# A change to a kernel

A Trainium2 kernel in raw Bass. Each change is traced through the code before it is run; then its result is given, and at the end why.

## The inputs

From the reference program:

~~~python
D_MODEL = 1024
BATCH = 1
SEQ = 512
DEPTH = 2
HEAD_DIM = 64
GM_GROUPS = 4
GM_CHUNK = 128
GM_WIDTH = GM_GROUPS * HEAD_DIM
DA_HEADS = 4
DA_QK_DIM = HEAD_DIM // 2
DA_V_DIM = HEAD_DIM
DA_QK_WIDTH = DA_HEADS * 2 * DA_QK_DIM
DA_WIDTH = DA_HEADS * DA_V_DIM
NSA_HEADS = 8
NSA_KV_GROUPS = 2
NSA_WIDTH = NSA_HEADS * HEAD_DIM
NSA_KV_WIDTH = NSA_KV_GROUPS * HEAD_DIM
CMP_LEN = 32
CMP_STRIDE = 16
CMP_HIDDEN = 256
SLC_LEN = 64
SLC_TOPK = 16
WIN = 512
FORCE_BONUS = 1000.0
Q_BLOCK = 128
SLC_Q_BLOCK = 64
D_FF = 2816
ROPE_THETA = 10000.0
EPS = 1e-6
N_MOD = 9
D_MIX = GM_WIDTH + DA_WIDTH + NSA_WIDTH
IN_WIDTHS = (GM_WIDTH, GM_WIDTH,
             DA_QK_WIDTH, DA_QK_WIDTH, DA_WIDTH,
             NSA_WIDTH, NSA_KV_WIDTH, NSA_KV_WIDTH, NSA_KV_WIDTH,
             NSA_KV_WIDTH, NSA_KV_WIDTH, NSA_KV_WIDTH, 3 * NSA_HEADS)
D_IN = 2 * GM_WIDTH + 2 * DA_QK_WIDTH + DA_WIDTH + NSA_WIDTH + 6 * NSA_KV_WIDTH + 3 * NSA_HEADS
DEPTH_2 = 1
D_MIX_2 = D_MODEL
def setup_inputs(seed=0):
    out = dict(first_inputs(seed))
    for name, value in second_inputs(seed + 1).items():
        if name != "x":
            out[name + "_2"] = value
    return out
def setup_inputs(seed=0):
    import zlib
    import numpy as np
    out = dict(_drawn_inputs(seed))
    spreads = {}
    factors = {'gm_ln_g': 5.217, 'da_lambda': 8.0, 'da_sub_g': 4.984, 'nsa_cmp_pe': 28.253}
    for name, (base, spread) in spreads.items():
        noise = np.random.default_rng([zlib.crc32(name.encode()), seed]).standard_normal(out[name].shape)
        drawn = base * np.exp(spread * noise) if base else spread * noise
        out[name] = __import__('jax').numpy.asarray(drawn.astype(out[name].dtype))
    for name, factor in factors.items():
        out[name] = (out[name] * factor).astype(out[name].dtype)
    return out
~~~

## The kernel

This version passes the check below. Parts that the changes do not touch are left out, as marked.

~~~python
import math
from contextlib import ExitStack
import numpy as np
import concourse.bass as bass
from concourse import mybir
F32 = mybir.dt.float32
U32 = mybir.dt.uint32
F32R = mybir.dt.float32r
BF16 = mybir.dt.bfloat16
ALU = mybir.AluOpType
ACT = mybir.ActivationFunctionType
X = mybir.AxisListType.X
P = 128
D = 1024
S = 512
L = 2
KD = D // P
# ... lines 18 to 30 left out
C_IDENT, C_ONES, C_BLK, C_MASK, C_ROTD, C_ROTN = 0, 128, 256, 384, 512, 640
# ... lines 32 to 74 left out
        self.before, self.now = None, None
# ... lines 76 to 85 left out
        self.before = self.now
def modulate(nc, T, link, n):
    c = slice(24 * n, 24 * n + 16)
    link(nc.vector.tensor_tensor(T.mod[:, c], T.raw[:, c], T.par[:, P_BADA + 24 * n:P_BADA + 24 * n + 16], ALU.add))
    link(nc.vector.scalar_tensor_tensor(T.gain[:, 8 * n:8 * n + 8], T.mod[:, 24 * n + 8:24 * n + 16], 1.0,
                                        T.par[:, P_NG + 8 * n:P_NG + 8 * n + 8], ALU.add, ALU.mult))
def modulate_gate(nc, T, link, n):
    c = slice(24 * n + 16, 24 * n + 24)
    link(nc.vector.tensor_tensor(T.mod[:, c], T.raw[:, c], T.par[:, P_BADA + 24 * n + 16:P_BADA + 24 * n + 24], ALU.add))
    if n != 1:
        link(nc.vector.tensor_scalar(T.mod[:, c], T.mod[:, c], 0.5, None, ALU.mult))
def mod_dot(nc, T, dve, M, row, prod, out, d):
    dve.wait_ge(M["m_dot"], d + 1)
    nc.vector.tensor_tensor_reduce(prod, row, T.crow[:, :], 1.0, 0.0, ALU.mult, ALU.add, out).then_inc(M["m_dot"], 1)
TRIO = 3
GROUP = 4
# ... lines 102 to 108 stand in the diff
    turned = (ps[:, TRIO], psD[:, 0])
    part = T.eps[:, 13:14]
    with nc.Block() as block:
        @block.sync
        def _(sp):
            def group(g, q):
                sp.dma_start(wide[g][:, 2 * q:2 * q + 2], T.d["adaw"][g, :, 2 * q:2 * q + 2]).then_inc(M["m_wide"][4 * g + q], 16)
            def row(k):
                sp.dma_start(wrow[:, 8 + k], T.d["ada"][0, 4 + k // 2][:, k % 2]).then_inc(M["m_row"][k], 16)
            def weights(n):
# ... lines 119 to 129 stand in the diff
            row(0)
            weights(1)
            sp.dma_start(T.par[:, 0:P_LNG], T.d["par"][0][:, 0:P_LNG]).then_inc(M["lc_par"], 16)
            weights(2)
            row(1)
            row(2)
            for q in range(4):
                group(1, q)
            for k in range(3, KD):
                row(k)
            weights(3)
# ... lines 141 to 155 stand in the diff
                act.wait_ge(M["lc_x"][k // 4], 16)
                if k >= 3:
                    act.wait_ge(M["n_acc"], k - 2)
                nc.scalar.activation(sq[:, k % 2] if k else acc[:, :], T.xT[:, k], ACT.Square).then_inc(M["n_sq"], 1)
            def flat_line(g):
                act.wait_ge(M["m_line"], g + 1)
                nc.scalar.activation(line[:, g], psD[:, g], ACT.Copy).then_inc(M["m_flat"], 1)
            def round_weights(n):
                act.wait_ge(M["w_in"][n], 16)
                nc.scalar.activation(T.whi[:, n], raws[n], ACT.Copy).then_inc(M["w_hi"], 1)
            def high(k):
                act.wait_ge(M["m_shift"], k // GROUP + 1)
                act.wait_ge(M["n_xr"], k + 1)
                act.wait_ge(M["n_gain"], k + 1)
                nc.scalar.activation(hh[:, k], xr[:, k], ACT.Identity, scale=gain[:, k:k + 1],
                                     bias=shift[:, k:k + 1]).then_inc(M["n_hi"], 1)
                if k >= 2:
                    act.wait_ge(M["n_lo"], k - 1)
                nc.scalar.activation(v[:, k % 2], xr[:, k], ACT.Identity, scale=gain[:, k:k + 1],
                                     bias=shift[:, k:k + 1]).then_inc(M["n_v"], 1)
            for k in range(KD):
# ... lines 177 to 191 stand in the diff
        @block.tensor
        def _(pe):
            def dots(g):
                for c in range(KD):
                    pe.wait_ge(M["m_wide"][4 * g + c // 2], 16)
                    at = 32 * (c % 4)
                    mm = nc.tensor.matmul(psD[at:at + 32, g], T.ccol[:, c:c + 1].to_broadcast([P, 32]), wide[g][:, c],
                                          start=c < 4, stop=c >= 4, skip_group_check=True)
                mm.then_inc(M["m_line"], 1)
            def turn(g):
                pe.wait_ge(M["m_flat"], g + 1)
                for k in range(GROUP):
                    mm = nc.tensor.matmul(turned[g][:, k:k + 1], line[:, g, k * P:(k + 1) * P], part, start=True, stop=True,
                                          skip_group_check=True)
                mm.then_inc(M["m_turn"], 1)
            def trio(k):
                w = slice(k * P, (k + 1) * P)
                pe.wait_ge(M["n_hi"], k + 1)
# ... lines 210 to 222 stand in the diff
            spread(nc, T, pe, M["n_rstd"], T.psN).then_inc(M["n_rstd"], 1)
            pe.wait_ge(M["lc_silu"], 1)
            dots(0)
            turn(0)
            keep_busy(nc, T, pe, psE, 2)
            for n in range(TRIO - 1):
                pe.wait_ge(M["w_lo"], n + 1)
# ... lines 230 to 236 stand in the diff
        def _(dve):
            link = Chain(dve, M["m_ch"])
            link.add(nc.vector.memset(T.eps[:, 0:1], EPS))
            link.add(nc.vector.memset(T.eps[:, 1:2], LN_EPS))
            link.add(nc.vector.memset(part, 1.0 / 32))
            link(nc.vector.memset(T.zero[:, :], 0.0))
            def dot(k):
                dve.wait_ge(M["m_row"][k], 16)
                mod_dot(nc, T, dve, M, wrow[:, 8 + k], prod, T.raw[:, KD + k:KD + k + 1], k)
            def moved(g):
                c = slice(GROUP * g, GROUP * g + GROUP)
                dve.wait_ge(M["m_turn"], g + 1)
                nc.vector.tensor_tensor(shift[:, c], turned[g][:, 0:GROUP], T.par[:, P_BADA + GROUP * g:P_BADA + GROUP * g + GROUP],
                                        ALU.add).then_inc(M["m_shift"], 1)
            def slope(k):
                dve.wait_ge(M["m_dot"], k + 2)
                nc.vector.scalar_tensor_tensor(gain[:, k:k + 1], T.raw[:, KD + k:KD + k + 1], T.par[:, P_NG + k:P_NG + k + 1],
                                               above[:, k:k + 1], ALU.mult, ALU.add).then_inc(M["n_gain"], 1)
            def scaled(k):
                nc.vector.tensor_tensor(xr[:, k], T.xT[:, k], T.psN[:, :], ALU.mult).then_inc(M["n_xr"], 1)
            def low(k):
                dve.wait_ge(M["n_v"], k + 1)
                nc.vector.tensor_tensor(hl[:, k], v[:, k % 2], hh[:, k].bitcast(F32), ALU.subtract).then_inc(M["n_lo"], 1)
            def rest(n):
                dve.wait_ge(M["w_hi"], n + 1)
                nc.vector.tensor_tensor(T.wlo[:, n], raws[n], T.whi[:, n].bitcast(F32), ALU.subtract).then_inc(M["w_lo"], 1)
            for k in range(1, KD):
                dve.wait_ge(M["n_sq"], k + 1)
# ... lines 265 to 267 left out
            dve.wait_ge(M["n_root"], 1)
            invert(nc, T, M["n_rstd"])
            dve.wait_ge(M["lc_silu"], 2)
            dve.sem_inc(M["m_dot"], 1)
            dve.wait_ge(M["n_rstd"], 2)
# ... lines 273 to 285 left out
            for k in range(1, KD):
                dot(k)
                slope(k)
                if k == GROUP:
# ... lines 290 to 296 left out
S_SEMS = "w_in*2 w_hi w_lo w_mm "
Q_SEMS = "n_sq n_acc n_sum n_root n_rstd "
class Stream:
    def __init__(self, nc, T, M, first):
        self.nc, self.T, self.M, self.first = nc, T, M, first
    def ahead(self, sp=None, act=None, pool=None, pe=None):
        if sp is not None:
            for j in range(2):
                sp.sem_inc(self.M["w_in"][j], 32)
        if act is not None:
            act.sem_inc(self.M["w_hi"], 3)
        if pool is not None:
            pool.sem_inc(self.M["w_lo"], 5)
        if pe is not None:
            pe.sem_inc(self.M["w_mm"], 4)
    def load(self, sp, i, j):
        sp.wait_ge(self.M["w_lo"], i * 4 + j + 1)
        sp.dma_start(self.T.wraw[:, j % 2], self.T.d["wts"][self.first + i * 4 + j]).then_inc(self.M["w_in"][j % 2], 16)
    def landed(self, sp, n):
        sp.wait_ge(self.M["w_in"][n % 2], 16 * (n // 2) + 16)
    def round(self, act, i, j):
        act.wait_ge(self.M["w_in"][j % 2], i * 32 + 16 * (j // 2) + 16)
        act.wait_ge(self.M["w_mm"], i * 4 + j + 1)
        self.nc.scalar.activation(self.T.whi[:, j % 4], self.T.wraw[:, j % 2], ACT.Copy).then_inc(self.M["w_hi"], 1)
    def rest(self, pool, i, j):
        pool.wait_ge(self.M["w_hi"], i * 4 + j + 1)
        self.nc.gpsimd.tensor_tensor(self.T.wlo[:, j % 4], self.T.wraw[:, j % 2], self.T.whi[:, j % 4].bitcast(F32),
                                     ALU.subtract).then_inc(self.M["w_lo"], 1)
# ... lines 325 to 330 left out
    def slices(self, pe, i, j, out, xh, xl, k0, kt, first, last, x_split):
        pe.wait_ge(self.M["w_lo"], i * 4 + j + 3)
# ... lines 333 to 340 left out
    def pair(self, pe, out, xh, xl, x_hi, x_lo, n=0, done=0, order=range(KD)):
        pe.wait_ge(self.M["w_lo"], n + 4)
# ... lines 343 to 354 left out
def keep_busy(nc, T, pe, out, n, width=S):
    for _ in range(n):
        nc.tensor.matmul(out[:, 0:width], T.const[:, C_IDENT:C_IDENT + P], T.const[:, 0:width], start=True, stop=True,
                         skip_group_check=True)
HALVES = (slice(0, S // 2), slice(S // 2, S))
class Sums:
    def __init__(self, nc, T, M, acc, sq, ps):
        self.nc, self.T, self.M, self.acc, self.sq, self.ps = nc, T, M, acc, sq, ps
    def square(self, act, o, done):
# ... lines 364 to 367 left out
        if o < KD - 1:
            self.nc.scalar.activation(out, self.T.xT[:, o], ACT.Square).then_inc(self.M["n_sq"], 1)
            return
        for a, t in enumerate(HALVES):
            act.wait_ge(done, o + 1 + a)
            self.nc.scalar.activation(out[:, t], self.T.xT[:, o, t], ACT.Square).then_inc(self.M["n_sq"], 1)
    def add(self, pool, o):
        pool.wait_ge(self.M["n_sq"], o + 1)
# ... lines 376 to 378 left out
    def total(self, pe, spare):
        pe.wait_ge(self.M["n_acc"], KD - 2)
        token_sums(self.nc, self.T, self.ps, self.acc, True, False)
        for a in range(2):
            pe.wait_ge(self.M["n_sq"], KD + a)
            mm = token_sums(self.nc, self.T, self.ps, self.sq[:, (KD - 1) % 2], False, a == 1, range(2 * a, 2 * a + 2))
        mm.then_inc(self.M["n_sum"], 1)
    def root(self, act):
        act.wait_ge(self.M["n_sum"], 1)
        self.nc.scalar.activation(self.T.root[:, :], self.ps[:, 0:TT], ACT.Sqrt, bias=self.T.eps[:, 0:1]).then_inc(self.M["n_root"], 1)
    def rstd(self, dve):
        dve.wait_ge(self.M["n_root"], 1)
        invert(self.nc, self.T, self.M["n_rstd"])
    def spread(self, pe):
        spread(self.nc, self.T, pe, self.M["n_rstd"], self.T.psN)
def token_sums(nc, T, out, x, first, last, tiles=range(TT)):
    for t in tiles:
        mm = nc.tensor.matmul(out[:, t:t + 1], x[:, t * P:(t + 1) * P], T.const[:, C_ONES:C_ONES + 1],
                              start=first and t == 0, stop=last and t == TT - 1, skip_group_check=True)
# ... lines 398 to 400 left out
def spread(nc, T, pe, sem, out):
    pe.wait_ge(sem, 1)
    for t in range(TT):
        mm = nc.tensor.matmul(out[:, t * P:(t + 1) * P], T.inv[:, t:t + 1].to_broadcast([P, P]), T.const[:, C_IDENT:C_IDENT + P],
                              start=True, stop=True, skip_group_check=True)
    return mm
N_SEMS = "n_u n_hi n_lo "
def norm_split(nc, T, M, u, hi, lo, gain, shift, act=None, dve=None):
    slots = u.shape[1]
    for k in range(KD + 1):
        if act is not None and k < KD:
            act.wait_ge(M["n_u"], k + 1)
            nc.scalar.activation(hi[:, k], u[:, k % slots], ACT.Identity, bias=shift[:, k:k + 1]).then_inc(M["n_hi"], 1)
        if dve is not None:
            if k < KD:
                if slots == 2 and k >= 2:
                    dve.wait_ge(M["n_lo"], k - 1)
                nc.vector.scalar_tensor_tensor(u[:, k % slots], T.xT[:, k], gain[:, k:k + 1], T.psN[:, :],
                                               ALU.mult, ALU.mult).then_inc(M["n_u"], 1)
            if k:
                dve.wait_ge(M["n_hi"], k)
                nc.vector.scalar_tensor_tensor(lo[:, k - 1], u[:, (k - 1) % slots], shift[:, k - 1:k],
                                               hi[:, k - 1].bitcast(F32), ALU.add,
                                               ALU.subtract).then_inc(M["n_lo"], 1)
# ... lines 425 to 432 left out
def ffn(nc, T, layer, which):
# ... lines 434 to 445 left out
    with ExitStack() as ctx:
        sb = lambda n, s, t=F32: ctx.enter_context(nc.sbuf_tensor(n + T.tag + str(which), s, t))
        with ExitStack() as c2:
            wrow0 = c2.enter_context(nc.sbuf_tensor("m0_wrow" + T.tag + str(which), [P, 16, D], F32))
# ... lines 450 to 454 left out
        with ExitStack() as c2:
            erow = c2.enter_context(nc.sbuf_tensor("m_erow" + T.tag + str(which), [P, 2, 2, D], F32))
            eprod = c2.enter_context(nc.sbuf_tensor("m_eprod" + T.tag + str(which), [P, D], F32))
        with ExitStack() as c2:
            own = [c2.enter_context(nc.sbuf_tensor("m0_" + n + T.tag + str(which), s, F32))
                   for n, s in (("third", [P, D]), ("fourth", [P, D]), ("sq", [P, 2, S]), ("line", [P, 2, S]), ("acc", [P, S]))]
        with ExitStack() as c2:
            psE = c2.enter_context(nc.psum_tensor("m0_psE" + T.tag + str(which), [P, S], F32))
        c3 = ctx.enter_context(ExitStack())
        c3.enter_context(nc.sbuf_tensor("f_hold" + T.tag + str(which), [P, 2 * (KF - KL), S], F32R))
# ... lines 465 to 468 left out
        with ExitStack() as c2:
            c2.enter_context(nc.sbuf_tensor("m0_hold" + T.tag + str(which), [P, KD, S], F32))
# ... lines 471 to 474 left out
        wrow = sb("m_wrow", [P, 3, 2, D])
        prod = sb("m_prod", [P, D])
        ps = ctx.enter_context(nc.psum_tensor("f_ps" + T.tag + str(which), [P, 4, S], F32))
        psD = ctx.enter_context(nc.psum_tensor("f_psD" + T.tag + str(which), [P, 2, S], F32))
        if begun:
            first_products(nc, T, wrow0, own, xr0, hh, hl, sg, a32[:, :, :].rearrange("p a t -> p (a t)"), ps, psD, psE)
        M = T.sems.take(nc, f"ffn{which}", FFN_SEMS)
# ... lines 482 to 484 left out
        with nc.Block() as block:
            @block.sync
            def _(sp):
                T.sems.zero_before(sp)
                W.ahead(sp=sp)
                if begun:
                    for j in range(2):
                        sp.sem_inc(M["w_in"][j], 16)
# ... lines 493 to 528 left out
            def _(pool):
                W.ahead(pool=pool)
                if begun:
                    pool.sem_inc(M["w_lo"], 1)
# ... lines 533 to 544 left out
            def _(act):
                W.ahead(act=act)
                if begun:
                    act.sem_inc(M["w_hi"], 1)
                else:
                    norm_split(*norm, act=act)
                def silu(i, g):
                    act.wait_ge(M["w_mm"], i * 4 + 2 * g + 5)
                    act.wait_ge(M["f_prod"], i * 2 + g + 1)
                    nc.scalar.activation(sg[:, g], ps[:, 2 * g], ACT.Silu).then_inc(M["f_silu"], 1)
# ... lines 555 to 575 left out
            def _(pe):
# ... lines 577 to 579 left out
                else:
                    keep_busy(nc, T, pe, ps[:, 3], 2)
                    W.pair(pe, ps, hh, hl, M["n_hi"], M["n_lo"])
                for j in (3,) if begun else (2, 3):
                    W.times(pe, 0, j, ps[:, j], hh, hl)
                with pe.Fori(1, KF // 2) as i:
                    for j in range(4):
                        pe.wait_ge(M["f_prod"], i * 2 + j // 2 + 1)
                        W.times(pe, i, j, ps[:, j], hh, hl)
# ... lines 589 to 598 left out
                keep_busy(nc, T, pe, psD[:, 0], 4, P)
                Q.spread(pe)
            @block.vector
            def _(dve):
# ... lines 603 to 606 left out
                def gated(i, g, hi, lo):
                    dve.wait_ge(M["f_silu"], i * 2 + g + 1)
                    dve.wait_ge(M["w_mm"], i * 4 + 2 * g + 6)
                    nc.vector.tensor_tensor(a32[:, g], sg[:, g], ps[:, 2 * g + 1], ALU.mult).then_inc(M["f_prod"], 1)
# ... lines 611 to 642 left out
                for o in range(KD):
# ... lines 644 to 649 left out
                    if o == 2 and not which:
                        dve.wait_ge(M["f_exp"], 1)
                        link(nc.vector.tensor_tensor(lt[:, 2:3], lt[:, 0:1], lt[:, 1:2], ALU.subtract))
                        link(nc.vector.tensor_tensor(T.lam[:, 0:1], lt[:, 2:3],
                                                     T.const[:, C_LAM + 2 * layer:C_LAM + 2 * layer + 1], ALU.add))
                        link(nc.vector.tensor_tensor(T.lam[:, 1:2], T.par[:, P_SUBG:P_SUBG + 1],
                                                     T.const[:, C_LAM + 2 * layer + 1:C_LAM + 2 * layer + 2], ALU.mult))
# ... lines 657 to 673 left out
def proj_mix(nc, T, layer):
    with ExitStack() as ctx:
        M = T.sems.take(nc, "proj_mix", N_SEMS + S_SEMS + "p_rope p_wt p_hi p_lo p_tmm p_tout z_act z_dve "
                                "r_w r_rot r_t1 r_rope r_ch r_var r_root r_tri r_vn r_gelu r_sq r_sg r_y r_sig "
                                "c_w1 c_pe c_zero c_mm1 c_silu c_turn c_hid c_mm2 c_k c_rot")
# ... lines 679 to 715 left out
        with nc.Block() as block:
# ... lines 717 to 737 left out
            def _(pool):
                W.ahead(pool=pool)
                def blocks(kv):
                    made = 8 * kv
                    for g in range(2):
                        pool.wait_ge(M["z_dve"], 2 * kv + g + 1)
                        src = T.z[:, (KC, VC)[kv] + g, :].rearrange("p (c l two) -> p l c two", two=2, l=8)
                        for par in range(2):
                            rows = slice(64 * par, 64 * par + 64)
                            for lo in range(2):
# ... lines 748 to 751 left out
                                pos = T.par[rows, col:col + 8].unsqueeze(2).to_broadcast([64, 8, NC])
# ... lines 753 to 757 left out
                pool.wait_ge(M["w_lo"], 5 + 3)
# ... lines 759 to 762 left out
                pool.wait_ge(M["w_lo"], 7 + 3)
# ... lines 764 to 772 left out
            def _(act):
# ... lines 774 to 777 left out
                for k in range(KD):
                    if k == 6:
                        act.wait_ge(M["n_lo"], KD)
# ... lines 781 to 787 left out
                for s in range(ROPE0 + 1, PROJ_T + 1):
# ... lines 789 to 800 left out
                    if s == 11:
                        act.wait_ge(M["c_mm1"], 1)
                        act.wait_ge(M["c_zero"], 5)
                        for kv in range(2):
                            rows = slice(64 * kv, 64 * kv + 2 * NC)
                            nc.scalar.activation(act_rows[rows], hidden[rows], ACT.Silu).then_inc(M["c_silu"], 1)
# ... lines 807 to 813 left out
            def _(pe):
                W.ahead(pe=pe)
                def rot(n):
# ... lines 817 to 821 left out
                    nc.tensor.matmul(psR[:, n % 2], T.const[:, r:r + P], T.z[:, z], start=True,
# ... lines 823 to 848 left out
                def turn_hidden():
                    pe.wait_ge(M["c_silu"], 2)
                    for a in range(2):
                        mm = nc.tensor.transpose(turned[:, a].rearrange("p k n -> p (k n)"), act_rows[:, a * P:(a + 1) * P],
                                                 T.const[:, C_IDENT:C_IDENT + P])
# ... lines 854 to 872 left out
                keep_busy(nc, T, pe, psZ[:, 1], 2)
                W.pair(pe, psZ, hh, hl, M["n_hi"], M["n_lo"])
                for s in range(2, PROJ_T):
# ... lines 876 to 890 left out
                    if s == 14:
                        pe.wait_ge(M["c_k"], 4)
                        nc.tensor.matmul(psK[:, 3, 0:NC], T.const[:, C_ROTN:C_ROTN + P], kr[:, :], start=True,
# ... lines 894 to 896 left out
                keep_busy(nc, T, pe, psR[:, (last - 1) % 2], 4, 256)
            @block.vector
            def _(dve):
# ... lines 900 to 921 left out
                nc.vector.tensor_copy(T.maskb[:, 0:P], T.const[:, C_IDENT:C_IDENT + P]).then_inc(M["c_zero"], 1)
                nc.vector.tensor_copy(T.maskb[:, P:2 * P], T.const[:, C_MASK:C_MASK + P]).then_inc(M["c_zero"], 1)
# ... lines 924 to 938 left out
                for t in range(TT):
                    link.add(nc.vector.tensor_tensor(v4[:, t], v4[:, t],
                                                     mu[:, t].unsqueeze(2).to_broadcast([P, 4, HD]), ALU.subtract))
# ... lines 942 to 954 left out
                for t in range(TT):
                    link.add(nc.vector.tensor_tensor(v4[:, t], v4[:, t],
                                                     rs[:, t].unsqueeze(2).to_broadcast([P, 4, HD]), ALU.mult))
# ... lines 958 to 960 left out
                for n in range(1, ROPED):
                    rope(n)
                    if n == 4:
                        dve.wait_ge(M["r_sg"], 1)
                        for a in range(2):
                            b = T.par[:, P_BS + a * P:P_BS + (a + 1) * P]
                            nc.vector.tensor_tensor(T.y[:, a].rearrange("p (n t) -> p n t", n=TT),
                                                    psT[:, a].rearrange("p (n t) -> p n t", n=TT),
                                                    b.unsqueeze(1).to_broadcast([P, TT, P]),
# ... lines 970 to 995 left out
def soft_attention(nc, T):
# ... lines 997 to 1016 left out
    with ExitStack() as ctx:
        M = T.sems.take(nc, "soft_attention", "a_s a_nm a_e a_rc a_pr a_ch a_t a_te a_td a_pv a_o "
                                "a_cs a_cm a_ce a_cp a_ct a_cte a_gate b_sq b_sum b_mean b_root b_wide b_mm b_y")
# ... lines 1020 to 1043 left out
        with nc.Block() as block:
# ... lines 1045 to 1048 left out
            def _(pe):
# ... lines 1050 to 1078 left out
                def values(v):
# ... lines 1080 to 1087 left out
                    for k in range(i + 1):
                        for b in range(1 if da else 2):
                            for r in range(2):
                                c = TD + t * P + 64 * r if da else (TVS, TVW)[b] + 64 * r
                                prob = PT[:, v % 2, r, 0, k] if da else PT[:, v % 2, b, r, k]
                                mm = nc.tensor.matmul(psO[64 * r:64 * r + 64, i * P:(i + 1) * P],
# ... lines 1094 to 1096 left out
                                                      skip_group_check=True)
                    if not da and closes:
                        pe.wait_ge(M["a_cte"], t + 1)
                        mm = nc.tensor.matmul(psO[:, :], T.vcmp[:, :], ctp[:, :], start=False, stop=True,
                                              skip_group_check=True)
# ... lines 1102 to 1316 left out
def out_proj(nc, T, at):
    with ExitStack() as ctx:
        M = T.sems.take(nc, "out_proj", S_SEMS + Q_SEMS + "x_hi x_lo o_res o_pre")
# ... lines 1320 to 1325 left out
        ps = ctx.enter_context(nc.psum_tensor("o_ps" + T.tag, [P, 4, S], F32))
# ... lines 1327 to 1385 left out
def second_mix(nc, T):
# ... lines 1387 to 1404 left out
    with ExitStack() as ctx:
        M = T.sems.take(nc, "second_mix", S_SEMS + "x_f x_hi x_lo p_wt v_tmm z_act z_dve "
                                "v_w v_pad v_diag v_ch v_conv v_dmm v_dc v_win v_pool v_mu v_cen v_sq v_var v_root v_rcp "
                                "v_nrm v_sc v_y k_c k_s k_sig k_scan k_w k_t k_te k_pv k_o "
                                "o_first o_piv o_low o_res n_acc n_sqa l_part l_mu l_msb l_cen l_cp l_sq l_sum l_var l_pre l_root n_rstd")
# ... lines 1410 to 1455 left out
        with nc.Block() as block:
# ... lines 1457 to 1469 left out
            def _(pe):
                W.ahead(pe=pe)
                def scores(un):
# ... lines 1473 to 1480 left out
                    nc.tensor.matmul(psS[:, un % 2, i * P:widths[i]], maskb[:, 0:P], maskb[:, P:2 * P], start=False,
                                     stop=True, skip_group_check=True).then_inc(M["k_s"], 1)
# ... lines 1483 to 1900 left out
def choose_first(nc, T, B, link, dve, M):
    full = [P, TOP, TOP]
    link.add(nc.vector.tensor_tensor(B["cand"].rearrange("p (a b) -> p a b", b=TOP),
                                     T.topv[:, 0].unsqueeze(2).to_broadcast(full),
                                     T.topv[:, 1].unsqueeze(1).to_broadcast(full), ALU.add))
# ... lines 1906 to 1923 left out
def choose_best(nc, T, B, link, M, n):
    full = [P, TOP, TOP]
    link.add(nc.vector.tensor_tensor(B["cand"].rearrange("p (a b) -> p a b", b=TOP),
                                     flat(T.topv, 2 * n, TOP).unsqueeze(2).to_broadcast(full),
                                     flat(T.topv, 2 * n + 1, TOP).unsqueeze(1).to_broadcast(full), ALU.add))
# ... lines 1929 to 1935 left out
def choose_pick(nc, T, B, link, dve, M, n):
# ... lines 1937 to 1941 left out
    iota = T.const[:, C_IOTA:C_IOTA + TOP].unsqueeze(1).to_broadcast(full)
    for m in range(2):
        link.add(nc.vector.tensor_tensor(eq[:, m], B["partf"][:, m].unsqueeze(2).to_broadcast(full), iota,
                                         ALU.is_equal))
    link.wait()
    for m in range(2):
        link.add(nc.vector.tensor_tensor(eq[:, m], eq[:, m], B["ti"][:, m].unsqueeze(1).to_broadcast(full),
# ... lines 1949 to 1957 left out
class Queries(Stream):
    def at(self, n):
        return n % 4 if n < 4 else n % 2
    def raw(self, n):
# ... lines 1962 to 1965 left out
        if n == AHEAD[3]:
            return self.T.const[:, C_ONES:C_ONES + D].rearrange("p (a b) -> p a b", a=4)
# ... lines 1968 to 1970 left out
    def load(self, sp, n):
# ... lines 1972 to 1974 left out
        else:
            sp.wait_ge(self.M["w_lo"], n + 1)
            sp.dma_start(self.raw(n), src).then_inc(self.M["w_in"][n % 2], 16)
    def round(self, act, n):
        if n in AHEAD:
            act.wait_ge(self.M["w_ahead"][n - AHEAD[0]], 16)
        else:
            apart = sum(1 for a in AHEAD if a < n and a % 2 == n % 2)
            act.wait_ge(self.M["w_in"][n % 2], 16 * (n // 2 - apart) + 16)
        act.wait_ge(self.M["w_mm"], n + 1 if n < 6 else n + 3)
        hi = self.T.whi[:, self.at(n)].rearrange("p (a b) -> p a b", a=self.raw(n).shape[1])
        self.nc.scalar.activation(hi, self.raw(n), ACT.Copy).then_inc(self.M["w_hi"], 1)
    def rest(self, pool, n):
        pool.wait_ge(self.M["w_hi"], n + 1)
        hi = self.T.whi[:, self.at(n)].rearrange("p (a b) -> p a b", a=self.raw(n).shape[1])
        lo = self.T.wlo[:, self.at(n)].rearrange("p (a b) -> p a b", a=self.raw(n).shape[1])
        self.nc.gpsimd.tensor_tensor(lo, self.raw(n), hi.bitcast(F32), ALU.subtract).then_inc(self.M["w_lo"], 1)
    def part(self, pe, n, out, xh, xl, k0, k1):
        if k0 == 0:
            pe.wait_ge(self.M["w_lo"], n + 3)
# ... lines 1995 to 1998 left out
def peer(nc, T):
# ... lines 2000 to 2015 left out
    with ExitStack() as ctx:
        M = T.sems.take(nc, "peer", S_SEMS + f"w_ahead*5 x_t x_n x_hi x_lo e_keys e_q e_q0 e_s0 e_s1 e_sc e_sv e_top e_ch e_x e_xo x_c x_cp g_uv*{LOW + TOPS + OWN + SPARE} "
                                "g_dot g_gelu g_w g_diag g_mm g_ln g_wide g_lnp g_al g_ch g_st g_cp g_rt g_fin g_out g_end h_dif h_exp h_pick h_some")
# ... lines 2019 to 2025 left out
        lnrow = T.mean[0:8, 0:2 * D // 8]
# ... lines 2027 to 2040 left out
        earlier = []
# ... lines 2042 to 2049 left out
        ident = T.const[:, C_IDENT:C_IDENT + P]
        def landed(eng, j):
            eng.wait_ge(M["g_uv"][slot_of[j]], 16 * turn_of[j] + 16)
        with nc.Block() as block:
# ... lines 2054 to 2105 left out
            def _(pe):
# ... lines 2107 to 2135 left out
                def widen(a):
# ... lines 2137 to 2141 left out
                    for k in range(4):
                        one = T.const[0:8, C_IDENT + 4 * a + k:C_IDENT + 4 * a + k + 1].to_broadcast([8, P])
# ... lines 2144 to 2146 left out
                def own_row(t):
# ... lines 2148 to 2150 left out
                    for c in range(2):
                        nc.tensor.matmul(banks[t % 2][c], aid[:, :], xtok[:, t, c * S:(c + 1) * S], start=True,
                                         stop=False, skip_group_check=True)
                def experts(s):
                    j0, size = sets[s]
                    for k in range(size):
# ... lines 2157 to 2162 left out
                        for c in range(2):
                            mm = nc.tensor.matmul(banks[t % 2][c], diag[:, s % 4, k],
                                                  slots[slot_of[j]][:, D + c * S:D + (c + 1) * S], start=False,
                                                  stop=j % (PH * TOP) == PH * TOP - 1, skip_group_check=True)
# ... lines 2167 to 2193 left out
                def group(t, n):
                    for k in range(TOP):
# ... lines 2196 to 2198 left out
                        for c in range(2):
                            mm = nc.tensor.matmul(banks[t % 2][c], diag[:, (LOOPS + k // FOUR) % 4, k % FOUR],
                                                  slots[slot_of[j]][:, D + c * S:D + (c + 1) * S], start=False,
                                                  stop=k == TOP - 1, skip_group_check=True)
# ... lines 2203 to 2326 left out
            def _(dve):
# ... lines 2328 to 2358 left out
                def dots(s):
# ... lines 2360 to 2366 left out
                    for k in range(size):
                        j = j0 + k
                        u = slots[slot_of[j]][:, 0:D]
# ... lines 2370 to 2466 left out
                def four(n, q, t):
                    dve.wait_ge(M["g_w"], n * TOP + FOUR * (q + 1) - TOP)
                    for k in range(FOUR):
                        j = LOOP0 * TOP + FOUR * q + k
                        u = slots[slot_of[j]][:, 0:D]
# ... lines 2472 to 2499 left out
def build(nc, d):
    T = Tensors()
    T.d = d
    T.sems = Handover()
    with ExitStack() as ctx:
        sb = lambda n, s: ctx.enter_context(nc.sbuf_tensor(n, s, F32))
        T.const = sb("const", [P, C_ALL])
        T.xT = sb("xT", [P, KD, S])
        T.q1 = sb("q1", [P, Q_ALL])
        T.eps = sb("eps", [P, 16])
        T.zero = sb("zero", [P, P])
        with ExitStack() as cw:
            T.wraw = cw.enter_context(nc.sbuf_tensor("wraw", [P, 2, D], F32))
            T.whi = cw.enter_context(nc.sbuf_tensor("whi", [P, 4, D], F32R))
            T.wlo = cw.enter_context(nc.sbuf_tensor("wlo", [P, 4, D], F32R))
# ... lines 2515 to 2521 left out
            with ExitStack() as c2:
                s2 = lambda n, s, t=F32: c2.enter_context(nc.sbuf_tensor(n, s, t))
                T.xtok = s2("xtok", [P, TT, D])
                T.kept = s2("e_kept", [P, 2, 2 * PH, P])
                T.own = s2("g_own", [P, SLOTS_OWN, 2 * D])
# ... lines 2527 to 2553 left out
        T.low = sb("g_low", [P, 5, 2 * D])
        sb("g_hold", [P, 2 * S + TT * D + 4096 + SLOTS_OWN * 2 * D + 2048 + 2048 + 1024 + 3072 + 256 + 128 + small])
        T.top = sb("g_top", [P, 4, 2 * D])
        peer(nc, T)
def first_block(nc, T):
    with ExitStack() as c1:
        s1 = lambda n, s: c1.enter_context(nc.sbuf_tensor(n, s, F32))
        T.crow = s1("crow", [P, D])
        T.par = s1("par", [P, P_ALL])
        T.mod = s1("mod", [P, 80])
        T.gain = s1("gain", [P, 32])
        T.raw = s1("raw", [P, 112])
        T.lam = s1("lam", [P, 16])
        T.ccol = s1("ccol", [P, 64])[:, 0:KD]
# ... lines 2568 to 2587 left out
def constants():
    c = np.zeros((P, C_ALL), np.float32)
    rope = np.zeros((P, 4 * S), np.float32)
    p = np.arange(P)
    c[:, C_IDENT:C_IDENT + P] = np.eye(P)
    c[:, C_ONES:C_ONES + P] = 1.0 / D
    c[:, C_BLK:C_BLK + P] = (p[:, None] // HD == p[None] // HD) / HD
    c[:, C_MASK:C_MASK + P] = np.where(p[None] <= p[:, None], 0.0, NEG)
    c[:, C_STRICT:C_STRICT + P] = p[None] < p[:, None]
    c[:, C_BLK256:C_BLK256 + P] = 1.0 / 256
    for at, cos, sin, half in ((C_ROTD, C_COSD, C_SIND, 16), (C_ROTN, C_COSN, C_SINN, 32)):
        inv = np.float32(10000.0) ** (-np.arange(half, dtype=np.float32) / np.float32(half))
        ang = np.arange(S, dtype=np.float32)[:, None] * inv[None].astype(np.float32)
        rope[:, cos:cos + S] = np.cos(ang)[:, p % half].T
        rope[:, sin:sin + S] = np.sin(ang)[:, p % half].T
        low = p % (2 * half) < half
        rot = np.zeros((P, P), np.float32)
# ... lines 2605 to 2607 left out
    q = np.arange(TT)[None, :, None] * P + p[:, None, None]
    ok = 16 * np.arange(NC)[None, None] + 31 <= q
    c[:, C_CADD:C_CADD + TT * NC] = np.where(ok, 0.0, NEG).reshape(P, -1)
    c[:, C_CMUL:C_CMUL + TT * NC] = ok.reshape(P, -1)
# ... lines 2612 to 2614 left out
        c[:, C_LAM + 2 * l + 1] = 1.0 - li
    for t in range(16):
        for a in range(2):
            win = np.where(p < 64, (2, 8)[a], (4, 16)[a])
            c[:, C_INVC + 16 * a + t] = 1.0 / np.minimum(t + 1, win)
    c[:, C_IOTA:C_IOTA + 16] = np.arange(16)[None]
    c[:, C_SCALE:C_SCALE + NZ] = 1.0
    c[:, C_SCALE + DQ:C_SCALE + DQ + 2] = 32 ** -0.5
    c[:, C_SCALE + NQ:C_SCALE + NQ + 4] = 64 ** -0.5
    return c, rope
def tiles(w, cols):
    k, n = w.shape[0] // P, len(cols) // P
    return w[:, cols].reshape(k, P, n, P).transpose(2, 1, 0, 3).reshape(n, P, k * P)
def columns(v):
    return v.reshape(-1, P).T
def layouts(i):
    a = {}
# ... lines 2632 to 2638 stand in the diff
    par = np.zeros((L, P, P_ALL), np.float32)
    for l in range(L):
        par[l, :, P_BADA:P_BADA + 72] = columns(i["b_ada"][l])
        for n in range(3):
            par[l, :, P_NG + 8 * n:P_NG + 8 * n + 8] = columns(i["norm_g"][l, n])
        par[l, :, P_LNG:P_LNG + 256] = i["gm_ln_g"][l][None]
        par[l, :, P_BS:P_BS + 256] = np.repeat(i["gm_b_s"][l].reshape(2, 2, P), 64, axis=1).transpose(1, 0, 2).reshape(P, 256)
        par[l, :, P_SUBG] = np.tile(i["da_sub_g"][l], 2)
        par[l, :, P_LAMV:P_LAMV + 128] = i["da_lambda"][l].reshape(1, 128)
        par[l, :, P_PE:P_PE + 32] = i["nsa_cmp_pe"][l].reshape(2, 16, 2, HD).transpose(2, 3, 0, 1).reshape(P, 32)
    a["par"] = par
    r = np.arange
    o = 1280
    q = [np.concatenate([r(o + 64 * t, o + 64 * t + 64), r(o + 64 * (t + 4), o + 64 * (t + 4) + 64)]) for t in range(4)]
    dup = lambda s: np.concatenate([r(s, s + 64)] * 2 + [r(s + 64, s + 128)] * 2)
    zc = np.concatenate([r(0, 256), r(512, 768), r(768, 1024)] + q + [dup(1792), dup(1920), r(2048, 2176), r(2304, 2432)])
    tc = np.concatenate([r(256, 512), r(1024, 1280), r(2176, 2304), r(2432, 2560), r(2560, 2584)])
    a["wtok"] = c(i["w_in"][:, :, tc].reshape(L, KD, P, NTOK).transpose(0, 2, 1, 3))
    a["ws"] = c(i["gm_w_s"].transpose(0, 3, 1, 2))
    a["w1"] = c(i["nsa_cmp_w1"].reshape(L, 32, P, 256).transpose(0, 2, 1, 3))
    w2 = i["nsa_cmp_w2"].reshape(L, 2, 2, P, HD).transpose(0, 3, 1, 2, 4)
    a["w2"] = c(w2)
    a["w2d"] = c(np.concatenate([w2[:, :, 0], w2[:, :, 0]], -1))
    yr = np.concatenate([r(0, 512)] + [x - o + 512 for x in q])
    stream = []
    for l in range(L):
        for f in range(2):
            stream.append(np.stack([tiles(i[w][l, f], r(FF)) for w in ("ffn_w_gate", "ffn_w_up")], 1).reshape(-1, P, D))
            down = np.zeros((KD, 3, P, D), np.float32)
            for o, w in enumerate(tiles(i["ffn_w_down"][l, f], r(D))):
                for n, (k0, kt) in enumerate(((0, 8), (8, 7), (15, 7))):
                    down[o, n, :, 0:kt * P] = w[:, k0 * P:(k0 + kt) * P]
            stream.append(down.reshape(-1, P, D))
            if not f:
                stream.append(tiles(i["w_in"][l], zc)[list(Z_ORDER)])
                stream.append(tiles(i["w_out"][l][yr], r(D)))
    order = (2, 3, 0, 1, 12, 14, 4, 5, 13, 15, 6, 7, 10, 11, 8, 9)
    stream.append(tiles(i["w_in_2"][0], np.concatenate([r(P * n, P * n + P) for n in order])))
    stream.append(tiles(i["w_out_2"][0], r(D)))
    stream.append(tiles(i["peer_wq_2"][0], r(2048)))
    a["wts"] = np.concatenate(stream)
    second_layouts(i, a)
    return a
def second_layouts(i, a):
    c = np.ascontiguousarray
    r = np.arange
    q1 = np.zeros((P, Q_ALL), np.float32)
    q1[:, Q_CAW:Q_CAW + 62] = i["conv_a_w_2"][0].reshape(31, 2, P).transpose(2, 1, 0).reshape(P, 62)
    q1[:, Q_CCW:Q_CCW + 6] = i["conv_c_w_2"][0].reshape(3, 2, P).transpose(2, 1, 0).reshape(P, 6)
# ... lines 2688 to 2694 left out
    a["wtok2"] = c(w[:, 2048:].reshape(KD, P, 256).transpose(1, 0, 2))
    a["pw"] = c(i["pool_w_2"][0].reshape(2, P, HD).transpose(1, 0, 2))
    a["keys"] = c(i["peer_keys_2"][0].transpose(3, 0, 1, 2).reshape(P, 16, KEYS))
    a["uv"] = np.concatenate([i["peer_u_2"][0], i["peer_v_2"][0]], axis=1)
    a["ln2"] = c(np.broadcast_to(np.stack([i["ln2_g_2"][0], i["ln2_b_2"][0]]).reshape(8, 2 * D // 8), (8, 2 * D // 8)))
def kernel(**inputs):
# ... lines 2701 to 2704 left out
    for n, v in layouts({k: np.asarray(v) for k, v in inputs.items()}).items():
        arrays["in_" + n] = v
        d[n] = nc.dram_tensor("in_" + n, v.shape, F32, kind="ExternalInput").ap()
    d["out"] = nc.dram_tensor("out", (TT, P, D), F32, kind="ExternalOutput").ap()
    build(nc, d)
    got = run_bass_kernel_spmd(nc, [arrays], core_ids=[0])
    return got.results[0]["out"].reshape(1, S, D)
~~~

## The check

Each version is built for the chip and then run in the instruction-level simulator with its race detector on. The run must end, and the outputs must be finite and agree with the reference within bounds. A version can fail by a data race, a semaphore race, a deadlock, NaN or inf, wrong values, a read of memory that it has not written, or a refusal by the build. The simulator fills memory that was never written with NaN and refuses most reads of bytes that still belong to an earlier tile.

## Change 1, to the kernel above

~~~diff
--- before.py
+++ after.py
@@ -102,7 +102,7 @@
 def first_products(nc, T, wrow, own, xr, hh, hl, v, prod, ps, psD, psE):
     third, fourth, sq, line, acc = own
     M = T.sems.take(nc, "first", "lc_c lc_col lc_silu lc_const lc_x*2 lc_par lc_rest m_pre n_acc m_wide*8 m_row*8 m_dot m_ch m_bg m_line m_flat "
-                            "m_turn m_shift n_sq n_sum n_root n_rstd n_xr n_gain n_hi n_v n_lo w_in*6 w_hi w_lo")
+                            "m_turn m_copy m_shift n_sq n_sum n_root n_rstd n_xr n_gain n_hi n_v n_lo w_in*6 w_hi w_lo")
     raws = [T.wraw[:, 0], T.wraw[:, 1], third[:, :], fourth[:, :]]
     shift, gain, above = T.mod[:, 0:8], T.gain[:, 0:8], T.mod[:, 8:16]
     wide = [wrow[:, 4 * g:4 * g + 4].rearrange("p a d -> p (a d)").rearrange("p (c n) -> p c n", c=KD) for g in range(2)]
@@ -119,11 +119,11 @@
                 sp.dma_start(raws[n], T.d["wts"][n]).then_inc(M["w_in"][n], 16)
             def x(a):
                 sp.dma_start(T.xT[:, 4 * a:4 * a + 4], T.d["xT"][:, 4 * a:4 * a + 4]).then_inc(M["lc_x"][a], 16)
+            sp.dma_start(T.ccol[:, :], T.d["ccol"]).then_inc(M["lc_col"], 16)
+            sp.dma_start(T.crow[0:1, :], T.d["c"]).then_inc(M["lc_c"], 16)
             x(0)
-            sp.dma_start(T.ccol[:, :], T.d["ccol"]).then_inc(M["lc_col"], 16)
-            sp.dma_start(T.const[:, :], T.d["const"]).then_inc(M["lc_const"], 16)
+            sp.dma_start(T.const[:, 0:S], T.d["const"][:, 0:S]).then_inc(M["lc_const"], 16)
             x(1)
-            sp.dma_start(T.crow[:, :], T.d["c"]).then_inc(M["lc_c"], 16)
             for q in range(4):
                 group(0, q)
             weights(0)
@@ -141,15 +141,14 @@
             for n in (4, 5):
                 sp.wait_ge(M["w_lo"], n - 3)
                 sp.dma_start(T.wraw[:, n - 4], T.d["wts"][n]).then_inc(M["w_in"][n], 16)
+            sp.dma_start(T.const[:, S:], T.d["const"][:, S:]).then_inc(M["lc_rest"], 16)
             sp.dma_start(T.par[:, P_LNG:], T.d["par"][0][:, P_LNG:]).then_inc(M["lc_rest"], 16)
             sp.dma_start(T.q1[:, :], T.d["q1"]).then_inc(M["lc_rest"], 16)
             for n in (4, 5):
                 sp.wait_ge(M["w_in"][n], 16)
-            sp.wait_ge(M["lc_rest"], 32)
+            sp.wait_ge(M["lc_rest"], 48)
         @block.scalar
         def _(act):
-            act.wait_ge(M["lc_col"], 16)
-            nc.scalar.activation(T.ccol[:, :], T.ccol[:, :], ACT.Silu).then_inc(M["lc_silu"], 1)
             act.wait_ge(M["m_ch"], 4)
             nc.scalar.activation(T.eps[:, 12:13], T.eps[:, 0:1], ACT.Sqrt).then_inc(M["m_pre"], 1)
             def square(k):
@@ -177,15 +176,17 @@
                 square(k)
             act.wait_ge(M["n_sum"], 1)
             nc.scalar.activation(T.root[:, :], T.psN[:, 0:TT], ACT.Sqrt, bias=T.eps[:, 0:1]).then_inc(M["n_root"], 1)
-            act.wait_ge(M["lc_c"], 16)
-            nc.scalar.activation(T.crow[:, :], T.crow[:, :], ACT.Silu).then_inc(M["lc_silu"], 1)
+            act.wait_ge(M["lc_col"], 16)
+            nc.scalar.activation(T.ccol[:, :], T.ccol[:, :], ACT.Silu).then_inc(M["lc_silu"], 1)
+            act.wait_ge(M["m_copy"], 1)
+            nc.scalar.activation(T.crow[:, :].rearrange("p (a t) -> p a t", a=2), ps[:, 2:4], ACT.Silu).then_inc(M["lc_silu"], 1)
             round_weights(0)
             flat_line(0)
             for n in range(1, TRIO):
                 round_weights(n)
             for k in range(KD):
                 high(k)
-                if k == 3:
+                if k == 2:
                     flat_line(1)
                 if k == 6:
                     round_weights(3)
@@ -210,13 +211,18 @@
                 for j in range(TRIO):
                     nc.tensor.matmul(ps[:, j], T.whi[:, j, w], hh[:, k], start=k == 0, stop=False)
                     nc.tensor.matmul(ps[:, j], T.wlo[:, j, w], hh[:, k], start=False, stop=False)
-                if k == GROUP - 1:
+                if k == GROUP - 2:
                     turn(1)
                 pe.wait_ge(M["n_lo"], k + 1)
                 for j in range(TRIO):
                     nc.tensor.matmul(ps[:, j], T.whi[:, j, w], hl[:, k], start=False, stop=k == KD - 1)
             pe.wait_ge(M["lc_const"], 16)
-            keep_busy(nc, T, pe, psE, 5)
+            pe.wait_ge(M["lc_c"], 16)
+            for a in range(2):
+                mm = nc.tensor.matmul(ps[:, 2 + a], T.const[0:1, C_IDENT:C_IDENT + 1].to_broadcast([1, P]),
+                                      T.crow[0:1, a * S:a * S + S], start=True, stop=True, skip_group_check=True)
+            mm.then_inc(M["m_copy"], 1)
+            keep_busy(nc, T, pe, psE, 3)
             pe.wait_ge(M["n_acc"], KD - 1)
             token_sums(nc, T, T.psN, acc, True, True).then_inc(M["n_sum"], 1)
             keep_busy(nc, T, pe, psE, 1)
@@ -230,7 +236,7 @@
                 keep_busy(nc, T, pe, psE, 2 - n)
             pe.wait_ge(M["w_lo"], TRIO)
             for k in range(KD):
-                if k == GROUP - 1:
+                if k == GROUP - 2:
                     dots(1)
                 trio(k)
         @block.vector
@@ -2632,7 +2638,7 @@
     c = np.ascontiguousarray
     a["const"], a["rope"] = constants()
     a["xT"] = c(i["x"][0].T.reshape(KD, P, S).transpose(1, 0, 2))
-    a["c"] = c(np.broadcast_to(i["c"], (P, D)))
+    a["c"] = c(i["c"].reshape(1, D))
     a["ada"] = c(i["w_ada"].transpose(0, 2, 1).reshape(L, 36, 2, P, D).transpose(0, 1, 3, 2, 4))
     a["ccol"] = c(columns(i["c"]))
     a["adaw"] = c(i["w_ada"][0][:, 0:D].reshape(KD, P, 2, S).transpose(2, 1, 0, 3))
~~~

### Trace

1. Hunks in order.
 - The semaphore list of `first_products` gains `m_copy`.
 - Sync loads: `ccol` and `T.crow[0:1, :]` move to the front, and `const` is cut to columns 0:512 on `lc_const`.
 - Sync tail: `T.const[:, S:]` is loaded on `lc_rest`, and the wait rises from 32 to 48.
 - ACT head: the `ccol` Silu leaves.
 - ACT after the root: both Silus come here; the second reads `ps[:, 2:4]` after `m_copy`. `flat_line(1)` moves from k == 3 to k == 2.
 - PE: `turn(1)` moves to k == 2 inside `trio`; two K=1 matmuls into `ps[:, 2]` and `ps[:, 3]` are added with `m_copy`; `keep_busy` falls from 5 to 3; `dots(1)` moves to k == 2.
 - Host: `a["c"]` becomes (1, 1024).

2. Const split. Does anything in the block read columns at or past 512 before the late load? `C_IDENT, C_ONES, C_BLK, C_MASK` occupy 0:512. `keep_busy` reads `T.const[:, 0:width]` with width S=512; `token_sums` reads column 128; `spread` reads 0:128; the new matmul reads column 0. All of these are inside `lc_const`. `C_ROTD` at 512 is first used in `proj_mix`, and `C_LAM` in the ffn. Those come after the block, whose sync program ends with `sp.wait_ge(M["lc_rest"], 48)`. Some vector lines of this block are left out; the printed helpers there read `T.par`, `T.raw`, `T.xT` and `T.psN`, not const.

3. `lc_rest` counts. Three DMAs each add 16 and the only printed wait asks for the full 48. The Trainium skill's page on DMA warns that an intermediate count on a shared semaphore does not say which data landed; 48 is the complete sum, so no partial count can meet it. The two destination pieces of const are disjoint columns.

4. Copy of `c`. Host `i["c"].reshape(1, D)` with BATCH 1 gives [1,1024], and the destination `T.crow[0:1, :]` is [1,1024]. PE waits `lc_const` 16 and `lc_c` 16, then for a = 0, 1 multiplies stationary `const[0:1, 0:1]` broadcast to [1,128] by `crow[0:1, a*512:a*512+512]`. The stationary value is `np.eye(P)[0,0]` = 1. Contraction is one partition, both operands start at partition 0 and both are F32. The output is [128,512] fp32, exactly one bank, with `start=True`, so old accumulation bits do not matter. Each output row is 1.0 times c, finite and equal on all 128 partitions, which is what the old host broadcast supplied.

5. Second Silu. Input `ps[:, 2:4]` is [128,2,512]; output `T.crow` viewed as "p a t" with a=2 is [128,2,512], and index a*512+t matches the matmul slices. ACT may read PSUM, and one instruction over several PSUM banks is allowed on trn2. Does the write of row 0 race with PE's read of `crow[0:1]`? `mm.then_inc(M["m_copy"], 1)` sits on the second matmul, and the skill's TensorE page says matmuls complete in program order, so both reads and both writes precede `act.wait_ge(M["m_copy"], 1)`. The DMA write is ordered before the matmul by `lc_c`. Rows 1 to 127 are never loaded but the Silu writes all of them before `dve.wait_ge(M["lc_silu"], 2)` lets a dot read them.

6. Who else touches `ps` banks 2 and 3? `turned[0]` is `ps[:, 3]`. `turn(0)` waits `m_flat` 1, incremented by `flat_line(0)`, which ACT issues after the crow Silu and `round_weights(0)`. ACT's queue is strict FIFO per the Trainium skill, so the read is over when that increment arrives. `trio` writes `ps[:, 2]` only after `n_hi` 1, later still on ACT. Between the copy and the Silu, PE writes psE, psN and psD only. PSUM bank collision between the Silu and PE therefore needs psE to lie on bank 2 or 3 of `ps`.

7. Does psE overlap? In `ffn` psE is taken in a `with ExitStack() as c2` that closes, and `ps` is taken afterwards, so psE can share space with `ps`. Psum tensors between are not printed (465 to 474 are partly left out), but the printed order puts one released bank first and then a four-bank tensor, so the shared one would be `ps[:, 0]`. The copies use 2 and 3, which keeps the three `keep_busy` matmuls away from them. Bank 0 is restarted by `trio` with `start=k == 0` on the same engine.

8. `lc_silu` order. Both increments come from ACT: first ccol, then crow, as before. `pe.wait_ge(M["lc_silu"], 1)` precedes `dots(0)`, which reads ccol; FIFO makes the first increment the ccol one. ACT's own `lc_col` wait covers its load.

9. Deadlock at the front. ACT waits `n_sum`; PE gives it after `lc_const`, `lc_c`, the copies and `n_acc` 7. `n_acc` comes from DVE on `n_sq`, from ACT's squares, which no longer follow ccol. Then root, `n_root`, `invert`, `n_rstd` 1, `spread`. PE next waits `lc_silu` 1, and ACT reaches that with `lc_col` long done. The second Silu needs `m_copy`, incremented before `n_sum`. DVE waits `lc_silu` 2, then `n_rstd` 2, both reachable. No loop.

10. Deadlock in the shifted trio. PE now runs trio(0), trio(1), dots(1), trio(2). ACT runs high(0), high(1), high(2), `flat_line(1)`, high(3).
 - `flat_line(1)` needs `m_line` 2, given by dots(1), which needs trio(1), so `n_hi` 2 and `n_lo` 2.
 - `n_lo` 2 needs `n_v` 2, from high(1), already issued.
 - Inside trio(2) the first matmuls need `n_hi` 3 from high(2), which precedes `flat_line(1)`; then `turn(1)` needs `m_flat` 2, and the wait `n_lo` 3 follows it.
 - high(2)'s second activation needs `n_lo` 1.
 - high(4) needs `m_shift` 2, from `moved(1)` after `m_turn` 2. Before, that needed trio(2) finished with `n_lo` 3 and dots before trio(3); now less is asked.
 
 The new edge is high(3) after dots(1). It would bind only if DVE put something needing high(3) before low(1); `low(k)` waits on `n_v` k+1, and `rest(1)`, `rest(2)` need rounds made before high(0). The exact interleaving of DVE is left out.

11. Banks in the shift. `dots(1)` writes `psD[:, 1]`, `flat_line(1)` reads it after `m_line` 2, and `turn(1)` writes `psD[:, 0]` after `m_flat` 2, when `flat_line(0)`'s read of it is long over. `m_line`, `m_flat` and `m_turn` keep one increment per g in the same order. The middle trip k = 3 and last trip k = 7 keep their `n_hi` 4 / 8 and `n_lo` 4 / 8 waits.

12. `m_copy` is one name in the list that `take` handles, used by one increment and one wait; no count grows near a visible limit, and no SBUF or PSUM tensor is added.

13. Weighing. No fault found. The riskiest new access is the use of `ps[:, 3]` for the copy before `turn(0)` writes that bank, closed by `pe.wait_ge(M["m_flat"], g + 1)` behind ACT's in-order Silu. The residue is the unprinted DVE interleaving and the psE placement. The forecast is a pass.

Verdict before the run: it passes the check (chance of passing: 86 in 100).

### Result

The version passed the check.

## Why change 1 passed

A near version failed with a data race:

~~~text
PsumBankConflict: PSUM bank conflict (core 0): Activation READ(f_ps00) and the earlier PE WRITE(m0_psE00) both use PSUM bank 1, partitions 0-31, and nothing orders them: the earlier instruction is PE instruction #10 and engine Activation is only synchronized with PE instructions through #9.
Prior Instruction I-191 :  PE Matmult out=[dt.float32@m0_psE00_set:[[512, 128], [1, 512]]] in=[dt.float32@const_set:[[1344, 128], [1, 512]], dt.float32@const_set:[[1344, 128], [1, 128]]] start_tensor_calc=True stop_tensor_calc=True tile_size=(128, 128) tile_position=(0, 0) 
[cut]
~~~

From that version to this one:

~~~diff
--- before.py
+++ after.py
@@ -180,5 +180,5 @@
             nc.scalar.activation(T.ccol[:, :], T.ccol[:, :], ACT.Silu).then_inc(M["lc_silu"], 1)
             act.wait_ge(M["m_copy"], 1)
-            nc.scalar.activation(T.crow[:, :].rearrange("p (a t) -> p a t", a=2), ps[:, 0:2], ACT.Silu).then_inc(M["lc_silu"], 1)
+            nc.scalar.activation(T.crow[:, :].rearrange("p (a t) -> p a t", a=2), ps[:, 2:4], ACT.Silu).then_inc(M["lc_silu"], 1)
             round_weights(0)
             flat_line(0)
@@ -220,5 +220,5 @@
             pe.wait_ge(M["lc_c"], 16)
             for a in range(2):
-                mm = nc.tensor.matmul(ps[:, a], T.const[0:1, C_IDENT:C_IDENT + 1].to_broadcast([1, P]),
+                mm = nc.tensor.matmul(ps[:, 2 + a], T.const[0:1, C_IDENT:C_IDENT + 1].to_broadcast([1, P]),
                                       T.crow[0:1, a * S:a * S + S], start=True, stop=True, skip_group_check=True)
             mm.then_inc(M["m_copy"], 1)
~~~

The easiest place to break was the bank that carries `c` from PE to the Silu. After `mm.then_inc(M["m_copy"], 1)`, PE goes straight on to `keep_busy(nc, T, pe, psE, 3)`.

`psE` is taken in a `c2` stack that closes before `ps` is taken, so the two can share a bank. The message shows that they do: `m0_psE00` and `f_ps00` meet in PSUM bank 1. In the near version ACT read `ps[:, 0:2]`, and ACT was synchronised with PE only through #9, the last `token_sums` matmul, while the write to `m0_psE00` is #10, the `keep_busy` matmul after `token_sums`. That one message does not say which of the two slices is bank 1. From the printed allocation order it is likely `ps[:, 0]`.

The passing lines use `ps[:, 2 + a]` and `ps[:, 2:4]`, which leave the bank of `psE` alone. The rule is that two engines must not be in one bank and quadrant with nothing ordering them. It comes from the message and from the Trainium skill's PSUM page.

The later writers of the two banks are ordered: `turn(0)` waits `m_flat`, and `trio(0)` waits `n_hi`. ACT gives both after the Silu in its FIFO queue.

On a chip. No chip run of this version is shown, and a pass in the simulator leaves that open.

The trace in hindsight. The forecast was right. Step 7 decided it, with step 6: it asked whether `psE` lies on the copy banks and answered from the closed `c2` stack. It rested on partly left-out lines, so the slice `ps[:, 0]` was an inference. The near message confirms that `psE` shares a bank with `ps[:, 0:2]`, without saying which slice, and the pass fits slices 2 and 3 of `ps` being clear.

Step 13 named `ps[:, 3]` before `turn(0)` as the riskiest access; the near run shows the `psE` overlap was the place that broke, and step 13 kept it only as residue. Step 10's open DVE interleaving showed no deadlock in the run.

To carry over. When a change stages data in a PSUM bank for another engine to read, check whether filler matmuls issued after the signal write a tensor from an already closed allocation scope that shares that bank.
